# A change to a kernel

A Trainium2 kernel in raw Bass. Each change is traced through the code before it is run; then its result is given, and at the end why.

## The inputs

From the reference program:

~~~python
D_MODEL = 1024
BATCH = 1
SEQ = 512
DEPTH = 1
MIX_WIDTH = D_MODEL
CONV_CH = MIX_WIDTH // 2
RWKV_CH = MIX_WIDTH - CONV_CH
RWKV_HEAD = 64
RWKV_HEADS = RWKV_CH // RWKV_HEAD
CONV_WIDTH = 31
LORA_W = 64
LORA_A = 64
LORA_G = 128
RWKV_PROJ = 3 * RWKV_CH + LORA_W + LORA_A + LORA_G
IN_PROJ = 2 * CONV_CH + RWKV_PROJ
RWKV_SPLITS = [RWKV_CH, 2 * RWKV_CH, 3 * RWKV_CH, 3 * RWKV_CH + LORA_W, 3 * RWKV_CH + LORA_W + LORA_A]
PEER_HEADS = 8
PEER_NKEYS = 128
PEER_EXPERTS = PEER_NKEYS * PEER_NKEYS
PEER_DQ = 256
PEER_TOPK = 16
PEER_CHUNK = 128
RMS_EPS = 1e-6
LN_EPS = 1e-5
GN_EPS = 64e-5
F32 = jnp.float32
DEPTH_2 = 2
N_A = DEPTH_2 // 2
N_B = DEPTH_2 - N_A
DIFF_HEADS = 8
DIFF_HEAD_DIM = 64
DIFF_V_DIM = 2 * DIFF_HEAD_DIM
DIFF_QK_WIDTH = DIFF_HEADS * 2 * DIFF_HEAD_DIM
DIFF_V_WIDTH = DIFF_HEADS * DIFF_V_DIM
MLA_HEADS = 8
MLA_NOPE = 128
MLA_ROPE = 64
MLA_V = 128
Q_LORA = 384
KV_LORA = 256
D_FF = 4 * D_MODEL
ROPE_THETA = 10000.0
EPS = 1e-6
SUBLN_EPS = 1e-5
def setup_inputs(seed=0):
    out = dict(first_inputs(seed))
    for name, value in second_inputs(seed + 1).items():
        if name != "x":
            out[name + "_2"] = value
    return out
def setup_inputs(seed=0):
    import zlib
    import numpy as np
    out = dict(_drawn_inputs(seed))
    spreads = {}
    factors = {'norm_mix_g': 4.313,
     'conv_ln_w': 4.015,
     'conv_ln_b': 3.507,
     'rwkv_a0': 3.829,
     'rwkv_k_k': 2.708,
     'rwkv_k_a': 2.687,
     'rwkv_gn_w': 7.374,
     'rwkv_gn_b': 3.138,
     'norm_ffn_g': 8.0,
     'attn_norm_g_2': 3.04,
     'lambda_q2_2': 8.0,
     'lambda_k2_2': 6.97,
     'subln_g_2': 4.493,
     'kv_in_norm_g_2': 8.0,
     'kv_norm_g_2': 8.0,
     'q_norm_g_2': 8.0,
     'mlp_norm_g_2': 2.766,
     'final_norm_g_2': 8.018,
     'lambda_q1_2': 6.306,
     'lambda_k1_2': 3.106}
    for name, (base, spread) in spreads.items():
        noise = np.random.default_rng([zlib.crc32(name.encode()), seed]).standard_normal(out[name].shape)
        drawn = base * np.exp(spread * noise) if base else spread * noise
        out[name] = __import__('jax').numpy.asarray(drawn.astype(out[name].dtype))
    for name, factor in factors.items():
        out[name] = (out[name] * factor).astype(out[name].dtype)
    return out
~~~

## The kernel

This version passes the check below. Parts that the changes do not touch are left out, as marked.

~~~python
from contextlib import ExitStack
import itertools
import math
import numpy as np
import concourse.bass as bass
from concourse import mybir
F32 = mybir.dt.float32
F32R = mybir.dt.float32r
U32 = mybir.dt.uint32
ALU = mybir.AluOpType
ACT = mybir.ActivationFunctionType
AX = mybir.AxisListType.X
D, S_ = 1024, 512
WIN_ORDER = (2, 3, 0, 1, 10, 6, 7, 4, 5, 8, 9)
NEG = -1.0e30
NBANK = 8
# ... lines 17 to 21 left out
A_U = 5504
A_W0 = A_U + 8192
A_RAW = A_W0 + 8192
# ... lines 25 to 27 left out
A_GEL = A_G + 4096
# ... lines 29 to 67 left out
TILES = {"ada_w": (2048, 24, 8), "w_in": (2048, 11, 8), "w_out": (2048, 4, 8), "peer_w_q": (2048, 8, 8),
# ... lines 69 to 89 left out
    def tick(self, name, key=None, by=1):
        self.n[name] = self.n.get(name, 0) + by
        if key is not None:
            self.mark(name, key)
        return self.sem(name), by
    def mark(self, name, key):
        at = (name, key)
        assert not self.sure or self.value[at] == self.n[name], at
        self.value[at] = self.n[name]
    def at(self, name, key):
        return self.sem(name), self.value[(name, key)] if self.sure else 1
# ... lines 101 to 109 left out
        for i, key in enumerate(names):
# ... lines 111 to 116 left out
        for key in tail_keys(h):
# ... lines 118 to 121 left out
        up, down = f"w_up_{i}", f"w_down_{i}"
# ... lines 123 to 131 left out
    last, before = {4: None, 5: None, 6: None, 7: None}, {}
    keys = [k for k in plan if len(k) == 3]
    for key in keys:
# ... lines 135 to 139 left out
        slot = min(slots, key=lambda s: -1 if last[s] is None else plan[last[s]][0])
        before[key], last[slot] = last[slot], key
        plan[key] = plan[key][0:2] + (slot,)
    return before
class Net:
# ... lines 145 to 147 left out
        self.tick, self.mark, self.at, self.last = c.tick, c.mark, c.at, c.last
# ... lines 149 to 151 left out
        self.spot, self.turn = {}, 0
        self.used, self.emptied = {}, {}
        self.place_of, self.nbank, self.banks, self.freed = {}, 0, NBANK, [()] * NBANK
# ... lines 155 to 157 left out
        self.ps = ctx.enter_context(nc.psum_tensor("ps", [128, NBANK, 512], F32))
        m = plain("kept", 0, A_U)
        self.xT = fmat(m[:, 0:4096])
        self.const = m[:, 4096:4096 + NC1]
        at = 4096 + NC1
# ... lines 163 to 168 left out
        self.uh, self.ul = fmat(split("uh", A_U, 4096)[:, :]), fmat(split("ul", A_U + 4096, 4096)[:, :])
        self.wh, self.wl = [], []
# ... lines 171 to 183 left out
        self.gel = [scr[:, A_GEL - A_W2 + 512 * i:A_GEL - A_W2 + 512 * i + 512] for i in range(4)]
        self.A = [(self.uh[:, k, :], self.ul[:, k, :]) for k in range(8)]
        self.B = [(self.th[k // 4][:, k % 4, :], self.tl[k // 4][:, k % 4, :]) for k in range(8)]
        self.un = plain("un", A_U, A_U + 8192)[:, :]
        self.w01 = plain("w01", A_W0, A_W0 + 8192)[:, :]
    def C(self, name):
        a = CCOL[name]
        return self.const[:, a:a + 128] if a < NC1 else self.masks[:, a - NC1:a - NC1 + 128]
# ... lines 192 to 202 left out
        before, self.freed[b], self.place_of[tile] = self.freed[b], freed, b
# ... lines 204 to 216 left out
        width, slot = TILES[name][0], self.plan[key][1]
        before = self.before(key, 1)
# ... lines 219 to 223 left out
    def act_hi(self, e, key):
        n, slot, h = self.plan[key]
        width = TILES[key[0]][0]
        e.wait_ge(*self.at(f"raw{slot}", key))
        before = self.before(key, 2)
# ... lines 229 to 231 left out
    def pool_lo(self, e, key):
        n, slot, h = self.plan[key]
# ... lines 234 to 237 left out
    def parts(self, key, n):
        h, width = self.plan[key][2], TILES[key[0]][0]
        return tuple(a[:, 0:width].rearrange("p (k n) -> p k n", n=n) for a in (self.wh[h], self.wl[h]))
    @staticmethod
    def terms(wh, wl, xh, xl):
        return [(wh, xh), (wh, xl), (wl, xh)]
    def pe_gemm(self, e, name, chunks, x, ready, S, freed, first=None):
        width, n, nk = TILES[name]
        cw = width // nk
        for c in chunks:
            wh, wl = self.parts((name, c), cw)
# ... lines 249 to 264 left out
        b, before = self.bank(tile, freed)
# ... lines 266 to 276 left out
        b, before = self.bank(tile, freed)
# ... lines 278 to 285 left out
        b, before = self.bank(tile, freed)
# ... lines 287 to 303 left out
        at = []
# ... lines 305 to 324 left out
        b, before = self.bank(tile, freed)
        for f in before:
            e.wait_ge(*self.at(*f))
        for n, (w, ready) in enumerate(parts):
# ... lines 329 to 340 left out
        b, before = self.bank(tile, freed)
        for f in before:
            e.wait_ge(*self.at(*f))
        at = 0
        for w, ready in parts:
# ... lines 346 to 352 left out
        for row, ready in rows:
# ... lines 354 to 362 left out
        at = 0
        for first, n in spans:
# ... lines 365 to 394 left out
        S, D_ = "mix_act", "mix_dve"
# ... lines 396 to 431 left out
        S = "mix_pool"
# ... lines 433 to 447 left out
    def dve_mix(self, e):
        S, A_, P_ = "mix_dve", "mix_act", "mix_pe"
# ... lines 450 to 459 left out
        e.tensor_copy(r, self.bk("sums")[:, 0:4]).then_inc(*self.tick(S, "sums"))
# ... lines 461 to 492 left out
        for c in WIN_ORDER:
            for j in (2 * c, 2 * c + 1):
                if 4 <= j < 8:
                    continue
                ps = self.bk(("w_in", j))
# ... lines 498 to 506 left out
                dst = self.shifted(i)
# ... lines 508 to 516 left out
    def dve_conv(self, e, n, S):
        gated = fmat(self.half(9))
        for i, sh in self.conv_todo[:n]:
            acc = self.ps[:, 4 + i, sh:]
# ... lines 521 to 528 left out
    def pe_mix(self, e):
        S, D_ = "mix_pe", "mix_dve"
# ... lines 531 to 541 left out
        parts = [(self.half(places[n]), [(made, ("made", n))]) for n, made in ((1, "mix_pool"), (4, "mix_pool"), (7, D_))]
# ... lines 543 to 548 left out
    def pe_prep(self, e):
        S, A_, D_ = "prep_pe", "prep_act", "prep_dve"
        lo, sq = fmat(self.half(6)[:, 0:1024]), fmat(self.half(18))
        R = [self.half(17)[:, 0:512], self.half(17)[:, 512:1024]]
        def row(*chunks):
            parts = []
            for c in chunks:
                slot = self.plan[("ada_w", c)][1]
# ... lines 557 to 573 left out
        parts = [(self.half(i), [("mix_pool", ("made", 8 + n))]) for n, i in enumerate((1, 2, 3, 7, 5))]
# ... lines 575 to 596 left out
    def act_prep(self, e):
        S, D_, P_ = "prep_act", "prep_dve", "prep_pe"
        h = self.half
        k_, lo, g, conv = fmat(h(10)), fmat(h(6)[:, 0:1024]), fmat(h(5)), fmat(h(8))
# ... lines 601 to 630 left out
        S = "prep_pool"
# ... lines 632 to 636 left out
        S, A_, P_ = "prep_dve", "prep_act", "prep_pe"
# ... lines 638 to 732 left out
    def pe_four(self, e, tile, pairs, ready, freed):
        b, before = self.bank(tile, freed)
        for f in list(before) + list(ready):
            e.wait_ge(*self.at(*f))
        for q in range(4):
            terms = pairs(q)
# ... lines 739 to 741 left out
    def pe_invert(self, e, g):
        D_, A_, G_ = "chunk_dve", "chunk_act", "chunk_pool"
# ... lines 744 to 756 left out
        for name, src, ready in (("TB", Bb, []), ("TK", KM, [(A_, (g, "KM"))]), ("TV", VW, [(G_, (g, "VW"))])):
# ... lines 758 to 767 left out
        for lv in (2, 4, 8, 16, 32):
# ... lines 769 to 776 left out
            for cc in range(2):
                ready = [(A_, (g, "W", lv, cc))]
# ... lines 779 to 787 left out
        S, P_ = "chunk_act", "chunk_pe"
# ... lines 789 to 795 left out
        for name, src, dst in (("Bb", h(2), Bb), ("KM", h(3), KM)):
# ... lines 797 to 803 left out
        for name, dst in (("TB", TB), ("TK", TK), ("TV", TV)):
# ... lines 805 to 818 left out
        S, P_, D_ = "chunk_pool", "chunk_pe", "chunk_dve"
# ... lines 820 to 842 left out
        S, P_ = "chunk_dve", "chunk_pe"
# ... lines 844 to 852 left out
        for name, src, dst in (("Ab", h(1), Ab), ("Rb", h(0), Rb)):
# ... lines 854 to 897 left out
    def pe_run(self, e, g):
        D_, A_ = "chunk_dve", "chunk_act"
        Ab, Rb, TB, TK, TV, XT, NT, RBT, RKT = self.sets[g % 2]
        m4, ident = self.m4, self.C("ident")
        for cc in range(2):
# ... lines 903 to 905 left out
            ready = [state, (A_, (g, "TV", 1)), (D_, (g, "RBT", 1))]
# ... lines 907 to 924 left out
        S, P_ = "chunk_act", "chunk_pe"
# ... lines 926 to 939 left out
        S, P_ = "chunk_dve", "chunk_pe"
# ... lines 941 to 973 left out
        S = "chunk_pe"
# ... lines 975 to 982 left out
        S = "chunk_pool"
# ... lines 984 to 991 left out
        S = "chunk_dve"
# ... lines 993 to 999 left out
        S, D_ = "chunk_pe", "chunk_dve"
        conv, x2 = fmat(self.half(8)), self.shared[5]
        b, before = self.bank("cmean", (D_, "cmean"))
# ... lines 1003 to 1017 left out
        S, D_ = "chunk_act", "chunk_dve"
# ... lines 1019 to 1037 left out
        S, P_, A_ = "chunk_dve", "chunk_pe", "chunk_act"
# ... lines 1039 to 1075 left out
    def pe_out(self, e):
        S, D_, A_ = "out_pe", "out_dve", "out_act"
# ... lines 1078 to 1087 left out
        def ready(k):
            return (D_, ("ul", k))
# ... lines 1090 to 1092 left out
        S, D_, P_ = "out_act", "out_dve", "out_pe"
# ... lines 1094 to 1118 left out
        S, A_, P_ = "out_dve", "out_act", "out_pe"
# ... lines 1120 to 1159 left out
    def act_before_norm(self, e, j, S, D_, x_done, dst=None, gain=None, second=None, ready=()):
# ... lines 1161 to 1178 left out
    def dve_before_norm(self, e, j, S, A_, dst=None, gain=None, two=False):
# ... lines 1180 to 1184 left out
            e.tensor_tensor(g[0], g[0], g[1] if two else g[1 + j % 2], ALU.add).then_inc(*self.tick(S, ("acc", j)))
        if dst is not None:
            hi, lo = dst[j]
# ... lines 1188 to 1224 left out
        self.sums = [un[:, 6144 + 1024 * i:7168 + 1024 * i] for i in range(2)]
# ... lines 1226 to 1273 left out
    def pe_peer(self, e):
        S, D_, A_ = "peer_pe", "peer_dve", "peer_act"
        first = self.pe_choose(e, 0)
# ... lines 1277 to 1284 left out
        for tt in range(4):
            for half in range(2):
# ... lines 1287 to 1289 left out
                for k in range(4):
                    c = self.ps[:, b, 128 * k:128 * k + 128]
                    hi, lo = self.A[4 * half + k]
# ... lines 1293 to 1302 left out
    def act_peer(self, e):
        S, D_, P_ = "peer_act", "peer_dve", "peer_pe"
        first = self.act_choose(e, 0)
# ... lines 1306 to 1331 left out
        S = "peer_pool"
# ... lines 1333 to 1338 left out
    def dve_peer(self, e):
        S, A_, P_ = "peer_dve", "peer_act", "peer_pe"
        first = self.dve_choose(e, 0)
# ... lines 1342 to 1371 left out
        S, D_, A_ = "peer_pe", "peer_dve", "peer_act"
# ... lines 1373 to 1398 left out
        S, P_, D_ = "peer_act", "peer_pe", "peer_dve"
# ... lines 1400 to 1418 left out
    def dve_top16(self, e, rows, S):
        for half in range(2):
            parts = [(s_, v_[:, 8 * half:8 * half + 8], i_[:, 8 * half:8 * half + 8]) for s_, v_, i_ in rows]
# ... lines 1422 to 1432 left out
        S, P_, A_ = "peer_dve", "peer_pe", "peer_act"
# ... lines 1434 to 1465 left out
        for src, side, dst in ((a_u, 0, self.i1), (b_u, 1, self.i2)):
# ... lines 1467 to 1488 left out
        S = "peer_pool"
        lows = [k for k in self.keys if len(k) == 3]
        at = 0
# ... lines 1492 to 1511 left out
        for key in lows[at:]:
# ... lines 1513 to 1516 left out
        S, D_, A_ = "peer_pe", "peer_dve", "peer_act"
# ... lines 1518 to 1535 left out
        S = "peer_pe"
# ... lines 1537 to 1547 left out
        S, D_, P_ = "peer_act", "peer_dve", "peer_pe"
# ... lines 1549 to 1572 left out
        S, c, k = "peer_act", slice(n % 128, n % 128 + 1), n % 128
# ... lines 1574 to 1590 left out
    def dve_rows(self, e):
        S, A_, P_ = "peer_dve", "peer_act", "peer_pe"
        for n in range(-1, 512 + LAG):
            if n + 1 < 512:
                self.dve_dot(e, n + 1)
            if 0 <= n < 512 and self.both_add(n):
                v, w, acc = self.rows[self.row_of(n)][:, 1536:2048], self.weight[:, n % 128:n % 128 + 1], self.ps[:, 7, :]
# ... lines 1598 to 1600 left out
                    e.tensor_scalar(acc, v, w, None, ALU.mult).then_inc(*self.tick(S, ("acc", n)))
# ... lines 1602 to 1610 left out
        S, r = "peer_dve", self.row_of(n)
# ... lines 1612 to 1629 left out
    def tail_tiles(self):
# ... lines 1631 to 1645 left out
        un, ring, gel = A_U, A_RAW, A_GEL
        halves = []
        B, A = (cols(split(f"ts{i}", a, 4096), 256) for i, a in enumerate((t, u)))
# ... lines 1649 to 1678 left out
    def slot(self, tile, freed):
        b, before = self.bank(tile, freed)
        return self.ps[:, b, :], before
    def bh(self, tile, n=256):
        return self.ps[:, self.place_of.get(tile, 0), 0:n]
    def act_ahead(self, e, name, c, h):
        done = self.plan[(name, c, h)][0]
# ... lines 1686 to 1729 stand in the diff
        return self.small[:, 176 + i:177 + i]
    def tail_spread(self, e, H, tile, S, D_, freed):
        o, before = self.slot((S, tile), freed)
        for f in before:
            e.wait_ge(*self.at(*f))
        for i in range(2):
            e.wait_ge(*self.at(D_, (tile, i)))
            ins = e.matmul(o[:, 128 * i:128 * i + 128], self.C("ones"), H.diag[:, 128 * i:128 * i + 128],
# ... lines 1738 to 1743 left out
    def tail_act_norm(self, e, H, j, S, D_, x_done, dst=None, gain=None, second=None, ready=()):
# ... lines 1745 to 1749 left out
        if dst is not None:
            e.activation(dst[j][0], x, ACT.Identity, bias=0.0, scale=gain(j)).then_inc(*self.tick(S, ("hi", j)))
        if second is None:
            if j >= 3:
                e.wait_ge(*self.at(D_, ("acc", j - 2)))
            e.activation(g[1 + j % 2] if j else g[0], x, ACT.Square, bias=0.0, scale=1.0).then_inc(*self.tick(S, ("square", j)))
            return
        if j >= 2:
            e.wait_ge(*self.at(D_, ("acc", j - 1)))
        e.activation(g[1] if j else g[0], x, ACT.Square, bias=0.0, scale=1.0).then_inc(*self.tick(S, ("square", j)))
        if j >= 2:
            e.wait_ge(*self.at(D_, ("acc2", j - 1)))
# ... lines 1762 to 1767 stand in the diff
                e.wait_ge(*self.at(S, ("acc", j - 1)))
            e.tensor_tensor(g[0], g[0], g[1] if two else g[1 + j % 2], ALU.add).then_inc(*self.tick(S, ("acc", j)))
            if two:
                e.wait_ge(*self.at(A_, ("square2", j)))
# ... lines 1772 to 1796 stand in the diff
        e.reciprocal(r, r).then_inc(*self.tick(S, "rstd"))
        for _ in range(2):
            e.wait_ge(*self.last(S))
            e.tensor_tensor(r2, r2, r, ALU.mult).then_inc(*self.tick(S))
        e.wait_ge(*self.last(S))
        e.tensor_scalar(r2, r2, 1.0 / D, 1e-6, ALU.mult, ALU.add).then_inc(*self.tick(S, "ms2"))
        e.wait_ge(*self.at(A_, "root2"))
        e.reciprocal(r2, r2).then_inc(*self.tick(S))
        e.wait_ge(*self.last(S))
        e.tensor_tensor(both, r, r2, ALU.mult).then_inc(*self.tick(S, "both"))
    def gain(self, name, off=0):
        return lambda j: self.V(name, off + j)
# ... lines 1809 to 1812 left out
        S, D_ = f"join{H.h}_act", f"join{H.h}_dve"
# ... lines 1814 to 1819 left out
        S, A_, tt = f"join{H.h}_dve", f"join{H.h}_act", 2 * H.h + 1
# ... lines 1821 to 1848 left out
        o, before = self.slot((S, "turn", n), (A_, ("turn", n)))
# ... lines 1850 to 1859 left out
        o, before = self.slot((S, "meet", n), freed)
# ... lines 1861 to 1868 left out
    def pe_values(self, e, H, name, x, S, freed):
        width, n, nk = TILES[name]
        cw, per = width // nk, 2 if name == "w_v" else 1
        for c in range(n // per):
# ... lines 1873 to 1878 left out
            for part in range(per):
                key = (name, per * c + part, H.h)
                wh, wl = self.parts(key, cw)
                e.wait_ge(*self.at("lo", key))
                for tt in range(2):
                    s = slice(128 * tt, 128 * tt + 128)
                    for k in range(nk):
                        hi, lo = x(nk * part + k)
# ... lines 1887 to 1893 left out
    def pe_rope(self, e, S, key, x, ready, D_):
        o, before = self.slot((S, "rope", key), (D_, ("turned", key)))
        for f in before:
            e.wait_ge(*self.at(*f))
        e.wait_ge(*self.at(*ready))
        e.matmul(o[:, 0:256], self.C("rot"), x, start=True, stop=True).then_inc(*self.tick(S, ("rope", key)))
    def dve_rope(self, e, S, P_, key, x, tmp, rc, rsin):
        e.wait_ge(*self.at(P_, ("rope", key)))
        e.wait_ge(*self.last(S))
        e.tensor_tensor(tmp, self.bh((P_, "rope", key)), rsin, ALU.mult).then_inc(*self.tick(S, ("turned", key)))
        e.tensor_tensor(x, x, rc, ALU.mult).then_inc(*self.tick(S))
        e.wait_ge(*self.last(S))
        e.tensor_tensor(x, x, tmp, ALU.add).then_inc(*self.tick(S, ("roped", key)))
    @staticmethod
    def head_tile(H, j):
        return H.q[:, j, :] if j < 8 else H.k[:, j - 8, :]
    def pe_diff(self, e, H):
        h = H.h
        S, D_, A_ = f"diff{h}_pe", f"diff{h}_dve", f"diff{h}_act"
        before = f"join{h}_dve"
        if h == 0:
            o, freed = self.slot("lambda", (A_, "lambda"))
            for f in freed:
                e.wait_ge(*self.at(*f))
            e.wait_ge(*self.at(D_, "lambda"))
            e.matmul(o[:, 0:2], self.C("ones"), self.small[:, 100:102], start=True,
# ... lines 1920 to 1933 stand in the diff
            w, qs = 128 * (qb + 1), self.queries(H, qb)
            own = 256 * h
            for c in range(2):
                p = slice(64 * c, 64 * c + 64)
                o, freed = self.slot((S, "score", n, c), (A_, ("exp", n, c)))
# ... lines 1939 to 1949 left out
        def turn(n, hh, qb):
# ... lines 1951 to 1958 left out
        yield from self.attention(H, scores, self.nothing, turn, meet)
        yield 2
        for pair in range(4):
# ... lines 1962 to 1968 stand in the diff
        if h == 0:
            lp = small[:, 100:102]
            e.wait_ge(*self.at(P_, "lambda"))
            e.activation(lp, self.bh("lambda", 2), ACT.Exp, bias=0.0, scale=1.0).then_inc(*self.tick(S, "lambda"))
        for j in range(16):
            if j == 0:
                for name, at, st in (("root", "ms", small[:, 200:202]), ("root2", "ms2", small[:, 240:242])):
                    e.wait_ge(*self.at(D_, at))
                    e.activation(st, st, ACT.Sqrt, bias=0.0, scale=1.0).then_inc(*self.tick(S, name))
            e.wait_ge(*self.at(P_, ("w_qk", j)))
# ... lines 1979 to 1981 left out
            e.copy(self.head_tile(H, j), self.bh((P_, "w_qk", j))).then_inc(*self.tick(S, ("qk", j)))
# ... lines 1983 to 1998 left out
        def scores(n, hh, qb):
            w, ee = 128 * (qb + 1), H.E[n % 4]
            for c in range(2):
# ... lines 2002 to 2004 left out
                if n >= 4 and c == 0:
                    e.wait_ge(*self.at(P_, ("turn", n - 4)))
# ... lines 2007 to 2009 left out
        def turn(n, hh, qb):
# ... lines 2011 to 2013 left out
        def meet(n, hh, qb):
            e.wait_ge(*self.at(P_, ("meet", n)))
            e.copy(H.o[:, hh, self.queries(H, qb)], self.bh((P_, "meet", n), 128)).then_inc(*self.tick(S, ("o", n)))
            if qb % 2:
                e.wait_ge(*self.last(S))
                e.activation(H.q[:, hh, :], H.o[:, hh, :], ACT.Square, bias=0.0, scale=1.0).then_inc(*self.tick(S, ("sq", hh)))
# ... lines 2020 to 2026 stand in the diff
        yield from self.act_residual(e, H, S, D_, P_, "w_o_a", self.gain("mlp_norm_g_2"))
    def act_residual(self, e, H, S, D_, P_, name, gain):
        for j in range(8):
            e.wait_ge(*self.at(P_, (name, j)))
            if H.h == 0 and j == 0:
                for kept in ("st_ka", "st_va") if name == "w_o_a" else ("st_kna", "st_vma", "st_kra"):
# ... lines 2033 to 2036 left out
    def dve_residual(self, e, H, S, A_, P_, name, gain):
        self.mark(S, "before")
        for j in range(8):
            x = self.xT[:, j, H.hs]
            e.wait_ge(*self.at(P_, (name, j)))
            e.tensor_tensor(x, x, self.bh((P_, name, j)), ALU.add).then_inc(*self.tick(S, ("x", j)))
# ... lines 2043 to 2046 left out
    def dve_diff(self, e, H):
        h, small = H.h, self.small
        S, A_, P_ = f"diff{h}_dve", f"diff{h}_act", f"diff{h}_pe"
        lp, nl, sg8 = small[:, 100:102], small[:, 102:103], small[:, 103:104]
        if h == 0:
# ... lines 2052 to 2056 left out
            e.tensor_tensor(nl, lp[:, 1:2], lp[:, 0:1], ALU.subtract).then_inc(*self.tick(S))
            e.wait_ge(*self.last(S))
            e.tensor_scalar(nl, nl, -0.2, None, ALU.add).then_inc(*self.tick(S))
# ... lines 2060 to 2066 stand in the diff
                e.wait_ge(*self.at(P_, "both"))
                e.tensor_tensor(H.rc, H.rc, self.bh((P_, "both")), ALU.mult).then_inc(*self.tick(S))
                e.tensor_tensor(H.rsin, H.rsin, self.bh((P_, "both")), ALU.mult).then_inc(*self.tick(S, "tables"))
                self.tail_diagonals(e, H, small[:, 200:202], "rstd1", S)
                e.wait_ge(*self.at(P_, "rstd1"))
                for i in range(8):
# ... lines 2073 to 2080 stand in the diff
            yield 1
            e.wait_ge(*self.at(P_, ("w_v", c, 0)))
            e.tensor_scalar(H.v[:, 0, 256 * c:256 * c + 256], self.bh((P_, "w_v", c, 0)), small[:, 244:245], None,
                            ALU.mult).then_inc(*self.tick(S, ("w_v", c, 0)))
            yield 1
        def scores(n, hh, qb):
            w = 128 * (qb + 1)
            for c in range(2):
                st = small[:, 104 + 8 * (n % 4) + 4 * c:108 + 8 * (n % 4) + 4 * c]
                e.wait_ge(*self.at(P_, ("score", n, c)))
                e.tensor_reduce(st[:, 0:1], self.bh((P_, "score", n, c), w), AX, ALU.max).then_inc(*self.tick(S))
# ... lines 2092 to 2117 left out
        def low(hh):
            e.wait_ge(*self.at(A_, ("uh", hh)))
            e.tensor_tensor(H.A[hh][1], H.o[:, hh, :], H.A[hh][0].bitcast(F32),
                            ALU.subtract).then_inc(*self.tick(S, ("ul", hh)))
# ... lines 2122 to 2134 left out
    def mlp_of(self, H, i):
        st, before = f"mlp{i}{H.h}", ("diff", "mla")[i] + f"{H.h}_dve"
        return st, before, f"w_up_{i}", f"w_down_{i}", (H.B, self.gain("kv_in_norm_g_2")) if i == 0 else (None, None)
    def pe_mlp(self, e, H, i):
        st, before, up, down, _ = self.mlp_of(H, i)
        S, D_, A_ = st + "_pe", st + "_dve", st + "_act"
# ... lines 2141 to 2163 stand in the diff
                key = (down, 4 * g + j // 2, H.h)
                wh, wl = self.parts(key, 256)
                if j % 2 == 0:
                    e.wait_ge(*self.at("lo", key))
                o, freed = self.slot((S, "v", g, j), (D_, ("x", g, j)))
# ... lines 2169 to 2178 left out
    def act_mlp(self, e, H, i):
        st, before, up, down, (dst, gain) = self.mlp_of(H, i)
        S, D_, P_ = st + "_act", st + "_dve", st + "_pe"
        for what, g in self.turns():
            s2 = g % 2
            if what == "values":
                for j in range(8):
                    if g == 7:
                        self.tail_act_norm(e, H, j, S, D_, (D_, ("x", g, j)), dst, gain, None,
                                           [(P_, ("s", g, 3)), (D_, ("hidden", g, 3))])
                    if j % 2 and j > 1:
                        self.act_ahead(e, down, 4 * g + j // 2 - 1, H.h)
                    yield 0.5
                if g == 7:
                    self.act_ahead(e, down, 4 * g + 3, H.h)
# ... lines 2194 to 2200 stand in the diff
                    e.activation(x, x, ACT.Square, bias=0.0, scale=1.0).then_inc(*self.tick(S))
                    e.wait_ge(*self.last(S))
                    if g >= 2:
                        e.wait_ge(*self.at(P_, ("v", g - 2, 7)))
                    e.copy(H.A[4 * s2 + u][0], x).then_inc(*self.tick(S, ("hi", g, u)))
                self.act_ahead(e, up, 4 * g + t, H.h)
                yield 1
    def dve_mlp(self, e, H, i):
        st, before, up, down, (dst, gain) = self.mlp_of(H, i)
        S, A_, P_ = st + "_dve", st + "_act", st + "_pe"
        def positive(g, t):
            x = self.bh((P_, "s", g, t))
            e.wait_ge(*self.at(P_, ("s", g, t)))
            e.scalar_tensor_tensor(out=x, in0=x, scalar=0.0, in1=H.rs, op0=ALU.max,
                                   op1=ALU.mult).then_inc(*self.tick(S, ("ready", g, t)))
        def low(g, t):
            x, (hi, lo) = self.bh((P_, "s", g, t)), H.A[4 * (g % 2) + t]
            e.wait_ge(*self.at(A_, ("hi", g, t)))
            e.tensor_tensor(lo, x, hi.bitcast(F32), ALU.subtract).then_inc(*self.tick(S, ("hidden", g, t)))
        for what, g in self.turns():
# ... lines 2221 to 2239 left out
            for j in range(8):
# ... lines 2241 to 2246 left out
                e.tensor_tensor(x, x, self.bh((P_, "v", g, j)), ALU.add).then_inc(*self.tick(S, ("x", g, j)))
                if g == 7 and j:
                    self.tail_dve_norm(e, H, j - 1, S, A_, dst, gain)
                yield 0.5
        self.tail_dve_norm(e, H, 7, S, A_, dst, gain)
    def pe_mla(self, e, H):
        h = H.h
# ... lines 2254 to 2277 stand in the diff
        yield 1
        def scores(n, hh, qb):
            w, qs, own = 128 * (qb + 1), self.queries(H, qb), 256 * h
            o, freed = self.slot((S, "score", n), (A_, ("exp", n)))
            for f in freed:
                e.wait_ge(*self.at(*f))
            if n == 0:
                e.wait_ge(*self.at(D_, ("roped", 3)))
                e.wait_ge(*self.at(A_, ("qn", 7)))
# ... lines 2287 to 2294 left out
            e.matmul(o[:, 128 * qb:w], self.C("ident"), self.C("causal"), start=False,
                     stop=True).then_inc(*self.tick(S, ("score", n)))
        def turn(n, hh, qb):
            self.pe_turn(e, S, n, qb, H.mE[n % 4], A_, D_)
        def meet(n, hh, qb):
            if n == 0 and h:
                e.wait_ge(*self.at("ld_vma", 0))
# ... lines 2302 to 2308 stand in the diff
        def norm(tile, n, dim):
            for i in range(n):
# ... lines 2311 to 2317 stand in the diff
                e.copy(H.A[i][0], H.gel[i]).then_inc(*self.tick(S, (tile, "uh", i)))
            yield 1
        for c in range(3):
            e.wait_ge(*self.at(P_, ("w_dkv", c)))
# ... lines 2322 to 2328 stand in the diff
        g2 = self.gain("attn_norm_g_2", 8)
        for j in range(8):
            e.activation(H.B[j][0], self.xT[:, j, H.hs], ACT.Identity, bias=0.0,
                         scale=g2(j)).then_inc(*self.tick(S, ("next", j)))
        for j in range(8):
            e.wait_ge(*self.at(P_, ("ukv_k", j)))
            if j % 2:
                e.copy(H.kn[:, j, :], self.bh((P_, "ukv_k", j))).then_inc(*self.tick(S, ("kn", j)))
# ... lines 2337 to 2339 left out
        for c in range(2):
            e.wait_ge(*self.at(P_, ("ukv_v", c, 1)))
            e.copy(H.vm[:, 1, 512 * c:512 * c + 512], self.bh((P_, "ukv_v", c, 1), 512)).then_inc(*self.tick(S, ("ukv_v", c, 1)))
# ... lines 2343 to 2375 left out
        def turn(n, hh, qb):
# ... lines 2377 to 2385 left out
    def dve_mla(self, e, H):
        h, small, cc, rms = H.h, self.small, H.cc, H.gel[3]
        S, A_, P_ = f"mla{h}_dve", f"mla{h}_act", f"mla{h}_pe"
        def norm(tile, n, gain):
# ... lines 2390 to 2394 left out
            r = self.bh((P_, tile, "sums"))
            e.wait_ge(*self.at(A_, (tile, "root")))
            e.reciprocal(r, r).then_inc(*self.tick(S))
            for i in range(n + 1):
# ... lines 2399 to 2402 left out
                if i:
                    hi, lo = H.A[i - 1]
                    e.wait_ge(*self.at(A_, (tile, "uh", i - 1)))
                    e.tensor_tensor(lo, H.gel[i - 1], hi.bitcast(F32), ALU.subtract).then_inc(*self.tick(S, (tile, "ul", i - 1)))
# ... lines 2407 to 2425 left out
        for j in range(8):
            hi, lo = H.B[j]
# ... lines 2428 to 2457 left out
        def scores(n, hh, qb):
            w, st = 128 * (qb + 1), small[:, 104 + 4 * (n % 4):108 + 4 * (n % 4)]
            e.wait_ge(*self.at(P_, ("score", n)))
            e.tensor_reduce(st[:, 0:1], self.bh((P_, "score", n), w), AX, ALU.max).then_inc(*self.tick(S))
# ... lines 2462 to 2469 left out
        def meet(n, hh, qb):
            hi, lo = H.A[hh]
            qs = self.queries(H, qb)
            e.wait_ge(*self.at(A_, ("put", n)))
            e.tensor_tensor(lo[:, qs], self.bh((P_, "meet", n), 128), hi[:, qs].bitcast(F32),
                            ALU.subtract).then_inc(*self.tick(S, ("put", n)))
        yield from self.attention(H, scores, softmaxed, self.nothing, meet)
# ... lines 2477 to 2488 stand in the diff
        yield 2
        r = self.bh((P_, "sums"))
        e.wait_ge(*self.at(f"final{H.h}_act", "root"))
# ... lines 2492 to 2499 left out
    def sp_final(self, e, H, out):
        xo = out.rearrange("(k p) n -> p k n", p=128)
        for i in range(8):
            e.wait_ge(*self.at(f"final{H.h}_dve", ("y", i)))
            e.dma_start(xo[:, i, H.hs], H.gel[i % 4]).then_inc(*self.tick(f"out{i % 4}", (H.h, i), 16))
# ... lines 2505 to 2527 left out
    def sp_tail(self, e, H, out):
        h, d = H.h, self.d
        rope = d["rope"].rearrange("p (c n) -> p c n", n=512)
        first = [k for k in self.keys if len(k) == 3 and k[2] == h]
# ... lines 2532 to 2679 left out
~~~

## The check

Each version is built for the chip and then run in the instruction-level simulator with its race detector on. The run must end, and the outputs must be finite and agree with the reference within bounds. A version can fail by a data race, a semaphore race, a deadlock, NaN or inf, wrong values, a read of memory that it has not written, or a refusal by the build. The simulator fills memory that was never written with NaN and refuses most reads of bytes that still belong to an earlier tile.

## Change 1, to the kernel above

~~~diff
--- before.py
+++ after.py
@@ -1686,44 +1686,45 @@
         while self.ahead < len(self.keys) and self.plan[self.split_before[self.keys[self.ahead]]][0] <= done:
             self.act_hi(e, self.keys[self.ahead])
             self.ahead += 1
-    def tail_gemm(self, e, H, name, x, ready, S, freed, each=None):
+    def tail_gemm(self, e, H, name, x, ready, S, freed, each=None, first=1):
         width, n, nk = TILES[name]
         cw = width // nk
-        for c in range(n):
-            key = (name, c, H.h)
-            wh, wl = self.parts(key, cw)
-            e.wait_ge(*self.at("lo", key))
-            for j in range(c * (cw // 128), (c + 1) * (cw // 128)):
-                s = slice(128 * j - c * cw, 128 * j - c * cw + 128)
+        per = cw // 128
+        for j0 in [0] + list(range(first, n * per)):
+            tiles = range(first) if j0 == 0 else (j0,)
+            outs = []
+            for j in tiles:
+                key = (name, j // per, H.h)
+                wh, wl = self.parts(key, cw)
+                if j % per == 0:
+                    e.wait_ge(*self.at("lo", key))
                 o, before = self.slot((S, name, j), freed(j))
                 for f in before:
                     e.wait_ge(*self.at(*f))
-                for k in range(nk):
-                    if ready is not None and j == 0:
-                        e.wait_ge(*self.at(*ready(k)))
+                outs.append((j, o, wh, wl, slice(128 * (j % per), 128 * (j % per) + 128)))
+            for k in range(nk):
+                if ready is not None and j0 == 0:
+                    e.wait_ge(*self.at(*ready(k)))
+                for j, o, wh, wl, s in outs:
                     for i, (l, r) in enumerate(self.terms(wh[:, k, s], wl[:, k, s], *x(k))):
                         ins = e.matmul(o[:, 0:256], l, r, start=k == 0 and i == 0, stop=k == nk - 1 and i == 2)
-                ins.then_inc(*self.tick(S, (name, j)))
+                    if k == nk - 1:
+                        ins.then_inc(*self.tick(S, (name, j)))
+            for j in tiles:
+                key = (name, j // per, H.h)
                 self.used[key] = (S, (name, j))
                 if each is not None:
                     each(j)
                 yield nk / 8
-            self.spot[key] = self.turn
-    def tail_sums(self, e, acc, tile, S, freed):
-        o, before = self.slot(tile, freed)
-        for f in before:
-            e.wait_ge(*self.at(*f))
-        for i in range(2):
-            ins = e.matmul(o[:, i:i + 1], acc[:, 128 * i:128 * i + 128], self.C("ones")[:, 0:1], start=True,
-                           stop=True)
-        ins.then_inc(*self.tick(S, tile))
+                self.spot[key] = self.turn
     def tail_spread_sums(self, e, acc, tile, S, at, freed):
         o, before = self.slot(tile, freed)
         for f in before:
             e.wait_ge(*self.at(*f))
         e.matmul(o[:, 0:acc.shape[1]], self.C("ones"), acc, start=True, stop=True).then_inc(*self.tick(S, at))
-    def act_root(self, e, tile, P_, at, S, root, dim, eps, dst=None, n=256):
-        x = self.bh(tile, n)
+    def beside_tile(self, tile):
+        return self.ps[:, self.place_of.get(tile, 0), 256:512]
+    def act_root(self, e, x, P_, at, S, root, dim, eps, dst=None):
         e.wait_ge(*self.at(P_, at))
         e.activation(x if dst is None else dst, x, ACT.Sqrt, bias=self.eps(eps), scale=1.0 / dim).then_inc(*self.tick(S, root))
     def eps(self, i):
@@ -1762,6 +1763,11 @@
         e.activation(g[3] if j else g[2], x, ACT.Square, bias=0.0, scale=second(j)).then_inc(*self.tick(S, ("square2", j)))
     def tail_dve_norm(self, e, H, j, S, A_, dst=None, gain=None, two=False):
         g = H.gel
+        if dst is not None:
+            hi, lo = dst[j]
+            e.wait_ge(*self.at(A_, ("hi", j)))
+            e.scalar_tensor_tensor(out=lo, in0=self.xT[:, j, H.hs], scalar=gain(j), in1=hi.bitcast(F32), op0=ALU.mult,
+                                   op1=ALU.subtract).then_inc(*self.tick(S, ("lo", j)))
         if j:
             e.wait_ge(*self.at(A_, ("square", j)))
             if j > 1:
@@ -1772,25 +1778,21 @@
                 if j > 1:
                     e.wait_ge(*self.at(S, ("acc2", j - 1)))
                 e.tensor_tensor(g[2], g[2], g[3], ALU.add).then_inc(*self.tick(S, ("acc2", j)))
-        if dst is not None:
-            hi, lo = dst[j]
-            e.wait_ge(*self.at(A_, ("hi", j)))
-            e.scalar_tensor_tensor(out=lo, in0=self.xT[:, j, H.hs], scalar=gain(j), in1=hi.bitcast(F32), op0=ALU.mult,
-                                   op1=ALU.subtract).then_inc(*self.tick(S, ("lo", j)))
-    def pe_norm_sums(self, e, H, S, freed, before):
+    def pe_sums_beside(self, e, H, S, tile, before):
         e.wait_ge(*self.at(before, ("acc", 7)))
-        self.tail_spread_sums(e, H.gel[0], (S, "sums"), S, "sums", freed)
-    def pe_two_sums(self, e, H, S, D_, before):
-        e.wait_ge(*self.at(before, ("acc", 7)))
-        self.tail_sums(e, H.gel[0], (S, "sums"), S, (D_, "sums"))
-        e.wait_ge(*self.at(before, ("acc2", 7)))
-        self.tail_sums(e, H.gel[2], (S, "sums2"), S, (D_, "sums2"))
+        e.matmul(self.beside_tile(tile), self.C("ones"), H.gel[0], start=True, stop=True).then_inc(*self.tick(S, "sums"))
+    def pe_two_sums(self, e, H, S, before):
+        for acc, j, at, g in (("acc", 1, "sums", H.gel[0]), ("acc2", 2, "sums2", H.gel[2])):
+            o = self.beside_tile((S, "w_qk", j))
+            e.wait_ge(*self.at(before, (acc, 7)))
+            for i in range(2):
+                ins = e.matmul(o[:, i:i + 1], g[:, 128 * i:128 * i + 128], self.C("ones")[:, 0:1], start=True, stop=True)
+            ins.then_inc(*self.tick(S, at))
     def dve_two_norms(self, e, H, S, A_, P_):
         r, r2, both = self.small[:, 200:202], self.small[:, 240:242], self.small[:, 244:246]
-        e.wait_ge(*self.at(P_, (P_, "sums")))
-        e.tensor_copy(r, self.bh((P_, "sums"), 2)).then_inc(*self.tick(S, "sums"))
-        e.wait_ge(*self.at(P_, (P_, "sums2")))
-        e.tensor_copy(r2, self.bh((P_, "sums2"), 2)).then_inc(*self.tick(S, "sums2"))
+        for j, at, to in ((1, "sums", r), (2, "sums2", r2)):
+            e.wait_ge(*self.at(P_, at))
+            e.tensor_copy(to, self.beside_tile((P_, "w_qk", j))[:, 0:2]).then_inc(*self.tick(S, at))
         e.wait_ge(*self.last(S))
         e.tensor_scalar(r, r, 1.0 / D, 1e-6, ALU.mult, ALU.add).then_inc(*self.tick(S, "ms"))
         e.wait_ge(*self.at(A_, "root"))
@@ -1920,14 +1922,14 @@
                      stop=True).then_inc(*self.tick(S, "lambda"))
         def each(j):
             if j == 0:
-                self.pe_two_sums(e, H, S, D_, before)
-            if j == 1:
+                self.pe_two_sums(e, H, S, before)
+            if j == 3:
                 self.tail_spread(e, H, "both", S, D_, (D_, "tables"))
                 self.tail_spread(e, H, "rstd1", S, D_, (D_, "x"))
-            if j:
-                self.pe_rope(e, S, j - 1, self.head_tile(H, j - 1), (A_, ("qk", j - 1)), D_)
+            for i in range(3) if j == 3 else (j - 1,) if j > 3 else ():
+                self.pe_rope(e, S, i, self.head_tile(H, i), (A_, ("qk", i)), D_)
         yield from self.tail_gemm(e, H, "w_qk", lambda k: H.A[k], lambda k: (before, ("lo", k)), S,
-                                  lambda j: (A_, ("qk", j)), each)
+                                  lambda j: (A_, ("qk", j)), each, 3)
         self.pe_rope(e, S, 15, self.head_tile(H, 15), (A_, ("qk", 15)), D_)
         yield from self.pe_values(e, H, "w_v", lambda k: H.A[k], S, lambda tile: (A_ if tile[2] else D_, tile))
         def scores(n, hh, qb):
@@ -1962,7 +1964,8 @@
             e.wait_ge(*self.at(A_, ("sq", 2 * pair + 1)))
             sq = H.q[:, 2 * pair:2 * pair + 2, :].rearrange("p k n -> p (k n)")
             self.tail_spread_sums(e, sq, (S, "sub", pair), S, ("sub", pair), (D_, ("o", 2 * pair + 1)))
-        yield from self.tail_gemm(e, H, "w_o_a", lambda k: H.A[k], lambda k: (D_, ("ul", k)), S, lambda j: (D_, ("x", j)))
+        yield from self.tail_gemm(e, H, "w_o_a", lambda k: H.A[k], lambda k: (D_, ("ul", k)), S, lambda j: (D_, ("x", j)),
+                                  None, 3)
     def act_diff(self, e, H):
         h, small = H.h, self.small
         S, D_, P_ = f"diff{h}_act", f"diff{h}_dve", f"diff{h}_pe"
@@ -2020,7 +2023,7 @@
         yield from self.attention(H, scores, self.nothing, turn, meet)
         yield 2
         for pair in range(4):
-            self.act_root(e, (P_, "sub", pair), P_, ("sub", pair), S, ("sub", pair), 128, 1, None, 512)
+            self.act_root(e, self.bh((P_, "sub", pair), 512), P_, ("sub", pair), S, ("sub", pair), 128, 1)
         for hh in range(8):
             e.wait_ge(*self.at(D_, ("o", hh)))
             e.copy(H.A[hh][0], H.o[:, hh, :]).then_inc(*self.tick(S, ("uh", hh)))
@@ -2060,7 +2063,7 @@
         for j in range(16):
             if j == 0:
                 self.dve_two_norms(e, H, S, A_, P_)
-            if j == 1:
+            if j == 3:
                 e.wait_ge(*self.last(S))
                 self.tail_diagonals(e, H, small[:, 244:246], "both", S)
                 e.wait_ge(*self.at("ld_rope", h))
@@ -2073,8 +2076,8 @@
                     e.scalar_tensor_tensor(out=self.xT[:, i, H.hs], in0=self.xT[:, i, H.hs], scalar=self.V("final_g", i),
                                            in1=self.bh((P_, "rstd1")), op0=ALU.mult,
                                            op1=ALU.mult).then_inc(*self.tick(S, "x" if i == 7 else None))
-            if j:
-                self.dve_rope(e, S, P_, j - 1, self.head_tile(H, j - 1), H.tmps[(j - 1) % 4], H.rc, H.rsin)
+            for i in range(3) if j == 3 else (j - 1,) if j > 3 else ():
+                self.dve_rope(e, S, P_, i, self.head_tile(H, i), H.tmps[i % 4], H.rc, H.rsin)
             yield 1
         self.dve_rope(e, S, P_, 15, self.head_tile(H, 15), H.tmps[3], H.rc, H.rsin)
         for c in range(4):
@@ -2141,23 +2144,30 @@
         for what, g in self.turns():
             s2 = g % 2
             if what == "scores":
-                for t in range(4):
-                    key = (up, 4 * g + t, H.h)
-                    wh, wl = self.parts(key, 128)
-                    e.wait_ge(*self.at("lo", key))
-                    o, freed = self.slot((S, "s", g, t), (D_, ("hidden", g, t)))
-                    for f in freed:
-                        e.wait_ge(*self.at(*f))
+                for tiles in ((0, 1, 2), (3,)) if g == 0 else ((0,), (1,), (2,), (3,)):
+                    outs = []
+                    for t in tiles:
+                        key = (up, 4 * g + t, H.h)
+                        wh, wl = self.parts(key, 128)
+                        e.wait_ge(*self.at("lo", key))
+                        o, freed = self.slot((S, "s", g, t), (D_, ("hidden", g, t)))
+                        for f in freed:
+                            e.wait_ge(*self.at(*f))
+                        outs.append((t, o, wh, wl))
                     for k in range(8):
-                        if g == 0 and t == 0:
+                        if g == 0 and tiles[0] == 0:
                             e.wait_ge(*self.at(before, ("lo", k)))
-                        for n, (l, r) in enumerate(self.terms(wh[:, k, :], wl[:, k, :], *H.B[k])):
-                            ins = e.matmul(o[:, 0:256], l, r, start=k == 0 and n == 0, stop=k == 7 and n == 2)
-                    ins.then_inc(*self.tick(S, ("s", g, t)))
-                    if g == 0 and t == 0:
-                        self.pe_norm_sums(e, H, S, (A_, "root"), before)
-                    self.used[key], self.spot[key] = (S, ("s", g, t)), self.turn
-                    yield 1
+                        for t, o, wh, wl in outs:
+                            for n, (l, r) in enumerate(self.terms(wh[:, k, :], wl[:, k, :], *H.B[k])):
+                                ins = e.matmul(o[:, 0:256], l, r, start=k == 0 and n == 0, stop=k == 7 and n == 2)
+                            if k == 7:
+                                ins.then_inc(*self.tick(S, ("s", g, t)))
+                    if g == 0 and tiles[0] == 0:
+                        self.pe_sums_beside(e, H, S, (S, "s", 0, 2), before)
+                    for t in tiles:
+                        key = (up, 4 * g + t, H.h)
+                        self.used[key], self.spot[key] = (S, ("s", g, t)), self.turn
+                        yield 1
                 continue
             e.wait_ge(*self.at(D_, ("hidden", g, 3)))
             for j in range(8):
@@ -2194,7 +2204,7 @@
                 continue
             for t in range(4):
                 if g == 0 and t == 0:
-                    self.act_root(e, (P_, "sums"), P_, "sums", S, "root", D, 0, H.rs)
+                    self.act_root(e, self.beside_tile((P_, "s", 0, 2)), P_, "sums", S, "root", D, 0, H.rs)
                 for u in () if g == 0 and t == 0 else (0, 1) if g == 0 and t == 1 else (t,):
                     x = self.bh((P_, "s", g, u))
                     e.wait_ge(*self.at(D_, ("ready", g, u)))
@@ -2254,24 +2264,24 @@
         S, D_, A_ = f"mla{h}_pe", f"mla{h}_dve", f"mla{h}_act"
         before = f"mlp0{h}_dve"
         def each(j):
-            if j == 0:
-                self.pe_norm_sums(e, H, S, (A_, "root"), before)
+            if j == 2:
+                self.pe_sums_beside(e, H, S, (S, "w_dkv", 2), before)
         def norm(tile, last_y):
             e.wait_ge(*self.at(D_, (tile, "sq")))
             self.tail_spread_sums(e, H.gel[0], (S, tile, "sums"), S, (tile, "sums"), (D_, (tile, "y", last_y)))
             yield 1
             yield 1
         yield from self.tail_gemm(e, H, "w_dkv", lambda k: H.B[k], lambda k: (before, ("lo", k)), S,
-                                  lambda j: (D_, ("w_dkv", j)), each)
+                                  lambda j: (D_, ("w_dkv", j)), each, 3)
         self.pe_rope(e, S, "k", H.kpe, (D_, ("w_dkv", 2)), D_)
         yield from norm("kv", 1)
         yield from self.tail_gemm(e, H, "ukv_k", lambda k: H.A[k], lambda k: (D_, ("kv", "ul", k)), S,
-                                  lambda j: (A_ if j % 2 else D_, ("kn", j)))
+                                  lambda j: (A_ if j % 2 else D_, ("kn", j)), None, 3)
         yield from self.pe_values(e, H, "ukv_v", lambda k: H.A[k], S, lambda tile: (A_ if tile[2] else D_, tile))
         yield from self.tail_gemm(e, H, "w_dq", lambda k: H.B[k], lambda k: (D_, ("next", k)), S, lambda j: (D_, ("w_dq", j)))
         yield from norm("q", 2)
         yield from self.tail_gemm(e, H, "uq_n", lambda k: H.A[k], lambda k: (D_, ("q", "ul", k)), S,
-                                  lambda j: (A_ if j % 2 else D_, ("qn", j)))
+                                  lambda j: (A_ if j % 2 else D_, ("qn", j)), None, 3)
         yield from self.tail_gemm(e, H, "uq_r", lambda k: H.A[k], None, S, lambda j: (A_, ("qr", j)))
         for j in range(4):
             self.pe_rope(e, S, j, H.qr[:, j, :], (A_, ("qr", j)), D_)
@@ -2302,7 +2312,7 @@
             self.pe_meet(e, H, S, n, hh, qb, self.vmA, H.vm, H.maT[n % 4], A_, (D_, ("put", n)))
         yield from self.attention(H, scores, self.nothing, turn, meet)
         yield from self.tail_gemm(e, H, "w_o_b", lambda k: H.A[k], lambda k: (D_, ("put", 2 * k + 1)), S,
-                                  lambda j: (D_, ("x", j)))
+                                  lambda j: (D_, ("x", j)), None, 3)
     def act_mla(self, e, H):
         h, small = H.h, self.small
         S, D_, P_ = f"mla{h}_act", f"mla{h}_dve", f"mla{h}_pe"
@@ -2311,7 +2321,7 @@
                 e.wait_ge(*self.at(D_, ("w_dkv" if tile == "kv" else "w_dq", 2)))
                 e.activation(H.gel[1 + i % 2] if i else H.gel[0], H.cc[:, i, :], ACT.Square, bias=0.0,
                              scale=1.0).then_inc(*self.tick(S, (tile, "sq", i)))
-            self.act_root(e, (P_, tile, "sums"), P_, (tile, "sums"), S, (tile, "root"), dim, 0)
+            self.act_root(e, self.bh((P_, tile, "sums")), P_, (tile, "sums"), S, (tile, "root"), dim, 0)
             yield 1
             for i in range(n):
                 e.wait_ge(*self.at(D_, (tile, "y", i)))
@@ -2322,7 +2332,7 @@
             if c == 0 and h == 0:
                 e.wait_ge(*self.at("st_ka", 0))
             if c == 0:
-                self.act_root(e, (P_, "sums"), P_, "sums", S, "root", D, 0, H.gel[3])
+                self.act_root(e, self.beside_tile((P_, "w_dkv", 2)), P_, "sums", S, "root", D, 0, H.gel[3])
             self.act_ahead(e, "w_dkv", c, h)
             yield 1
         yield from norm("kv", 2, 256)
@@ -2477,12 +2487,13 @@
         yield from self.dve_residual(e, H, S, A_, P_, "w_o_b", self.gain("mlp_norm_g_2", 8))
     def pe_final(self, e, H):
         S, D_ = f"final{H.h}_pe", f"final{H.h}_dve"
-        self.pe_norm_sums(e, H, S, (D_, ("y", 7)), f"mlp1{H.h}_dve")
+        e.wait_ge(*self.at(f"mlp1{H.h}_dve", ("acc", 7)))
+        self.tail_spread_sums(e, H.gel[0], (S, "sums"), S, "sums", (D_, ("y", 7)))
         yield 2
         yield 2
     def act_final(self, e, H):
         P_ = f"final{H.h}_pe"
-        self.act_root(e, (P_, "sums"), P_, "sums", f"final{H.h}_act", "root", D, 0)
+        self.act_root(e, self.bh((P_, "sums")), P_, "sums", f"final{H.h}_act", "root", D, 0)
         yield 4
     def dve_final(self, e, H):
         S, P_ = f"final{H.h}_dve", f"final{H.h}_pe"
~~~

### Trace

1. The diff, hunk by hunk.
- `tail_gemm`: a `first` argument. Tiles 0 to `first`-1 take their PSUM slots together, and their matmuls interleave over k.
- `tail_sums` goes. `beside_tile` gives columns 256:512 of a tile's bank. `act_root` takes an access pattern.
- `tail_dve_norm`: `lo` moves before the `acc` adds.
- `pe_sums_beside`, `pe_two_sums`, `dve_two_norms`: sums go into banks of GEMM tiles.
- Diff stage: spreads and ropes 0, 1, 2 move to j == 3; `w_qk` and `w_o_a` get first = 3.
- MLP: tiles (0, 1, 2) of g = 0 are grouped; sums go beside `("s", 0, 2)`.
- MLA: `w_dkv`, `ukv_k`, `uq_n`, `w_o_b` get first = 3; sums go beside `w_dkv` 2, issued in `each(2)`.
- Final: the same sums in their own slot.

2. Loop bounds. With first = 1, `[0] + list(range(1, n * per))` gives 0, 1, 2, ..., as before. With first = 3 and 16 tiles it gives 0, then 3 to 15, with `tiles` = 0, 1, 2 at the first trip. `w_qk`, cw = 128 and per = 1. Tile 0 waits for chunk 0, tile 1 for chunk 1, tile 2 for chunk 2, and tile 3 for chunk 3. `used` for chunk 1 becomes `("w_qk", 1)`, so the weights are released after their last reader.

3. Are three open accumulation groups harmful? The Trainium skill's PSUM page says a `first_mm` clears the written bits of its whole bank in the quadrants written. `outs` come from separate `slot` calls, so they hold separate banks provided the allocator rotates; lines 192 to 202 are partly left out. Each group starts at k == 0, i == 0 and stops at its own last term. No group loses its bits.

4. Does the sums matmul damage the tile beside it? `pe_two_sums` runs in `each(0)`, after the last matmul of tiles 0, 1 and 2. Its `start=True` clears bits but not data, and tiles 1 and 2 need no more accumulation. Output columns 256:258 lie inside the 512-column bank.

5. Can ACT read tile 1 while PE writes its sums? `("w_qk", 1)` is incremented before the sums. But ACT at j = 0 first waits for `ms` and `ms2` before any `qk` copy. DVE emits `ms` only after reading both sums, so both sums writes and both reads precede the copy of tile 1. DVE reading bank 1 while PE writes the second sums concerns two banks. Closed by `for name, at, st in (("root", "ms", ...`.

6. The same question in the MLP. ACT reads `beside_tile((P_, "s", 0, 2))` into `H.rs` after `sums`, and `positive` multiplies by `H.rs`, so it needs the root. The wait for it falls in lines 2221 to 2239, left out. For `w_dkv` 2, the DVE read uses `rms = H.gel[3]`, which the root writes; that wait is also among left-out lines.

7. `tail_dve_norm` order. `lo(j)` waits for `("hi", j)`, issued on ACT before `square(j)`. ACT reaches `hi(j)` after `square(j-1)`, which needs accumulations no later than j-2. For j = 7 those are 6 and lower, already issued by DVE. No cycle. `acc` 7 is still marked, so the PE wait has its producer.

8. Ropes. PE at j = 3 issues tile 3, the spreads, then ropes 0, 1, 2; DVE at j = 3 builds the tables and then runs ropes 0, 1, 2 with `tmps[0..2]`. At j = 4 both handle rope 3, and after the loop rope 15 with `tmps[3]`. Counts match: 3 + 12 + 1 = 16.

9. Weight buffers held by a group. For `up`, cw = 128, so tiles 0, 1, 2 are three chunks; `act_mla` calls `act_ahead` on `w_dkv` with c = 0, 1, 2, so it has three chunks as well. PE now waits for `lo` of all three before any matmul. The tail's slots begin as `last = {4: None, 5: None, 6: None, 7: None}`, shared by both halves' three-part keys, and `slot = min(slots, ...)` takes the least recently planned. Can chunk 2's slot be chunk 0's?

10. Order of keys: `spot[key] = self.turn` is set after each tile's yield in `tail_gemm`, and tile by tile with yields between in the MLP. If plan order follows `spot`, the group's chunks are still planned turns apart, though PE needs them in one turn. Between them the other half may consume chunks of its own. Suppose the other half is in its MLP, a chunk per turn: `w_dkv` 0, `up` 0, `w_dkv` 1, `up` 1, `w_dkv` 2. The fifth key in a four-slot rotation takes the slot of `w_dkv` 0.

11. In that case `act_hi` for `w_dkv` 2 waits through `self.before(key, 2)` for `used` of `w_dkv` 0, incremented at k == nk - 1 of the group. The group cannot begin, since it waits for `lo` of `w_dkv` 2. `act_ahead` would not even issue that `act_hi` until ACT has passed `w_dkv` 0. That is a cycle. If the other half is in attention, fewer keys intervene and the cycle is absent. The lag between halves and the choice of `slots` (lines 135 to 139) are left out.

12. A second place: `each` in MLA tests `if j == 2`, so PE yields twice before the sums, while ACT waits for `sums` at c == 0 and DVE behind it for the root. The other half's PE steps between those yields may need ACT or DVE work queued behind those waits. The old `if j == 0` put the sums before the first yield. Attention has slack through `H.E[n % 4]`, so a cycle depends on how its steps lag; the body of `attention` is left out.

13. Operand legality: the sums matmul writes 256 fp32 columns within one bank, and ACT and DVE read PSUM as fp32, which is allowed. `H.gel[0]` is overwritten in MLA only after `w_dkv` 2 is consumed, which by its use of `rms` follows the root.

14. Weighing. Races and wrong values find no support: the riskiest PSUM access, the sums beside tile 1, is closed by ACT's `ms` wait. The remaining hazard is three weight chunks required at once from slots shared by two halves, together with sums issued two yields late. Neither is certain from the printed lines, but both lead to engines waiting on each other. The forecast is a deadlock, with a pass nearly as likely.

Verdict before the run: it deadlocks (chance of passing: 47 in 100).

### Result

The version passed the check. It also gave the right result on a Trainium2 chip.

## Why change 1 passed

A near version deadlocked:

~~~text
DeadlockException: Deadlock detected!
simulate(): machine quiescent with 8 timeline(s) still parked — deadlock:
  Core 0: PE waits for ACT, ACT waits for DVE, DVE waits for PE.
  Core 0: PE is stuck at I-4339 (EventSemaphore, just before kernel.py:1901): s_diff0_act (Sem137) is 5 and must be >= 6. ACT I-18186 (TensorCopy, kernel.py:1985) would add 1, but comes 4 instructions after I-18179, where ACT is stuck; 117 more instructions would add to it.
[cut]
~~~

From that version to this one:

~~~diff
--- before.py
+++ after.py
@@ -2064,5 +2064,5 @@
             if j == 0:
                 self.dve_two_norms(e, H, S, A_, P_)
-            if j == 1:
+            if j == 3:
                 e.wait_ge(*self.last(S))
                 self.tail_diagonals(e, H, small[:, 244:246], "both", S)
@@ -2077,6 +2077,6 @@
                                            in1=self.bh((P_, "rstd1")), op0=ALU.mult,
                                            op1=ALU.mult).then_inc(*self.tick(S, "x" if i == 7 else None))
-            if j:
-                self.dve_rope(e, S, P_, j - 1, self.head_tile(H, j - 1), H.tmps[(j - 1) % 4], H.rc, H.rsin)
+            for i in range(3) if j == 3 else (j - 1,) if j > 3 else ():
+                self.dve_rope(e, S, P_, i, self.head_tile(H, i), H.tmps[i % 4], H.rc, H.rsin)
             yield 1
         self.dve_rope(e, S, P_, 15, self.head_tile(H, 15), H.tmps[3], H.rc, H.rsin)
~~~

The easiest break is the pairing of PE and DVE in the diff stage. PE now issues the "both" and "rstd1" spreads and ropes 0, 1 and 2 together under `if j == 3:`. DVE must not block on them earlier. It does not: its table block also stands under `if j == 3:`, and `for i in range(3) if j == 3 else (j - 1,) if j > 3 else ()` leaves j = 1 and 2 with only a yield.

The near version kept DVE's `if j == 1:` and `if j:`. DVE then queued PE-dependent waits ahead of work that came between its turns. In the message PE is in `pe_rope`. Counting the printed ticks (lambda, root, root2, then copies), value 5 ends with qk 1, and 6 is likely qk 2. ACT stood before that copy, waiting for DVE, and DVE waited for PE. Which DVE wait is not named; likely it is an early rope, with PE held by its `ready` or by the bank's earlier tile.

The rule comes from code and message: each engine runs its queue in order, so when one group is moved on PE, no wait left early on its consumer may stand ahead of work that PE still needs.

The diff stage's sums beside tiles 1 and 2 hold as well: ACT waits for `ms` and `ms2` before the qk copies.

The trace in hindsight. Step 8 reached the right place and rightly matched turns (j = 3 on both engines) and counts ("3 + 12 + 1 = 16"), but it never asked what DVE would block if its ropes stayed at j = 1. That was the real risk, and `if j == 3:` on both sides closes it.

Step 9's chunk counts hold, but steps 10 and 11 went wrong. "The fifth key in a four-slot rotation takes the slot of `w_dkv` 0" was a supposed key order, then used as a fault. "`act_ahead` would not even issue that `act_hi` until ACT has passed `w_dkv` 0" does not follow from the printed code: the loop walks the shared `self.keys` by `self.ahead`, so any earlier call, for either half, may issue it once `plan[self.split_before[...]][0] <= done`.

Step 12 raised a cycle through the delayed sums without naming any DVE or ACT work that PE needs between the two yields. No such cycle occurred in the passing run, nor did the slot cycle. Step 14 weighed these unshown possibilities above the closed pairing. Step 7's "6 and lower" should be 5 and lower by its own j-2; its conclusion stands.

To carry over. When one engine's instructions are regrouped into a later turn of interleaved streams, check that no consumer's wait left early stands ahead of work the producer still needs; where one does, move it to the same turn.
